# A change to a kernel

A Trainium2 kernel in Tile. Each change is traced through the code before it is run; then its result is given, and at the end why.

## The inputs

From the reference program:

~~~python
D_MODEL = 2048
BATCH = 1
SEQ = 256
DEPTH = 1
N_BRANCH = 4
BRANCH_W = 512
ML_HEADS = 4
ML_DQK = 64
ML_DV = 128
ML_CHUNK = 128
ML_CONV = 3
ATT_WINDOW = (128, 512, 2048)
ATT_DIL = (1, 4, 16)
ATT_NGROUP = 3
ATT_HEADS = 8
ATT_DH = 64
ATT_W = ATT_NGROUP * ATT_HEADS * ATT_DH
SG_CHUNK = 128
SG_GROUPS = 4
SG_DG = BRANCH_W // SG_GROUPS
POOL_WINDOWS = (2, 4, 8, 16)
POOL_DG = BRANCH_W // len(POOL_WINDOWS)
N_EGROUPS = 4
EXP_PER_GROUP = 8
N_EXPERTS = N_EGROUPS * EXP_PER_GROUP
TOP_K = 2
D_EXPERT = 512
MOE_BLOCK = 128
ALPHA = (2.0 * DEPTH) ** 0.25
BETA = (8.0 * DEPTH) ** -0.25
LN_EPS = 1e-5
NEG = -1e30
IN_SIZES = (ML_HEADS * ML_DQK, ML_HEADS * ML_DQK, ML_HEADS * ML_DV, ML_HEADS * ML_DV, 2 * 2 * ML_HEADS,
            ATT_W, ATT_W, ATT_W, BRANCH_W, BRANCH_W, BRANCH_W)
D_IN = sum(IN_SIZES)
IN_SPLITS = tuple(int(c) for c in np.cumsum(IN_SIZES)[:-1])
kernel_name = "hybrid_bidir_mlstm_dilattn_sgmlp_pool_hmoe"
_first_inputs = setup_inputs
~~~

The reference program's inputs, by name, type and shape:

~~~text
x: float32 [1, 256, 2048]
w_in: float32 [1, 2048, 7696]
ml_conv_w: float32 [1, 3, 512]
ml_gate_b: float32 [1, 2, 2, 4]
ml_norm_w: float32 [1, 512]
sg_ln_g: float32 [1, 512]
sg_ln_b: float32 [1, 512]
sg_w: float32 [1, 4, 128, 128]
sg_b: float32 [1, 4, 128]
pool_w: float32 [1, 4, 128, 128]
pool_scale: float32 [1, 512]
w_gate: float32 [1, 2048, 8192]
b_gate: float32 [1, 8192]
w_branch: float32 [1, 4, 512, 2048]
w_out: float32 [1, 2048, 2048]
ln1_g: float32 [1, 2048]
ln1_b: float32 [1, 2048]
w_router_group: float32 [1, 2048, 4]
b_router_group: float32 [1, 4]
w_router_expert: float32 [1, 2048, 32]
b_router_expert: float32 [1, 32]
w_exp_gate: float32 [1, 32, 2048, 512]
w_exp_up: float32 [1, 32, 2048, 512]
w_exp_down: float32 [1, 32, 512, 2048]
ln2_g: float32 [1, 2048]
ln2_b: float32 [1, 2048]
~~~

## The kernel

This version passes the check below. Parts that the changes do not touch are left out, as marked.

~~~python
from contextlib import ExitStack
from itertools import count
import concourse.bass as bass
import concourse.tile as tile
from concourse import mybir
from concourse.bass import ds
from concourse.masks import make_identity
from concourse._compat import with_exitstack
F32 = mybir.dt.float32
F32R = mybir.dt.float32r
I32 = mybir.dt.int32
BF = mybir.dt.bfloat16
AF = mybir.ActivationFunctionType
OP = mybir.AluOpType
AX = mybir.AxisListType.X
PSUM = bass.MemoryType.PSUM
P = 128
T = 256
D = 2048
KT = D // P
NB = 4
NE = 32
CAP = 64
DE = 512
ALPHA = 2.0 ** 0.25
EPS = 1e-5
NEG = -1e30
MQ, MV, MO, AQ, AK, AV, SU, SV, PP = 0, 512, 1024, 1552, 3088, 4624, 6160, 6672, 7184
KC = 2
RAWN, SPLN = 6, 3
IN_ORDER = [MQ, MV, MO, SU, SV, PP] + [c + 512 * g for c in (AV, AK, AQ) for g in range(3)]
MIXERS = 0, 2, 3, 1
RINGS, LATE, RESIDUAL = (5, 8, 3, 1, 1), 8, 3
TURN = (0, 5), (1, 8), (2, 1), (3, 1), (2, 2), (4, 1)
LAST = (0, 512), (512, 512), (1024, 512), (1536, 256), (1792, 256)
EARLY = 25, 40, 3
AHEAD = (0, 6, 12), (0, 6, 12), (0, 8), ()
WARM, START = 5, 40
@with_exitstack
def kernel_body(ctx: ExitStack, tc: tile.TileContext, a, out):
    nc = tc.nc
    V, S, G, PE = nc.vector, nc.scalar, nc.gpsimd, nc.tensor
    def pool(name, bufs=1, **kw):
        return ctx.enter_context(tc.tile_pool(name=name, bufs=bufs, **kw))
    loads_in_order = ExitStack()
    loads_in_order.enter_context(tc.manual_schedule(engines={mybir.EngineType.SP}))
# ... lines 47 to 50 left out
    splp = dense.enter_context(tc.tile_pool(name="splp", bufs=SPLN))
    rawp = dense.enter_context(tc.tile_pool(name="rawp", bufs=RAWN))
    bigm = dense.enter_context(tc.tile_pool(name="bigm", bufs=1))
    big = bigx.enter_context(tc.tile_pool(name="big", bufs=1))
    pacc = pool("pacc", 2, space=PSUM)
    psm = pool("psm", 4, space=PSUM)
    def big_tile(tag, dt, name):
        return big.tile([P, 4096], dt, tag=tag, name=name)
    def mid_tile(tag, dt, name):
        return bigm.tile([P, 12 * T if tag[-1] == "a" else 4 * T + 8], dt, tag=tag, name=name)
    def sm(name):
        return psm.tile([P, 512], F32, tag="sm", name=name)
    def acc2(name):
        return pacc.tile([P, 1024], F32, tag="acc", name=name)
    bg = []
    def tick():
        while bg:
            try:
                next(bg[0])
                return
            except StopIteration:
                bg.pop(0)
    def drain():
        while bg:
            tick()
    zeros = splp.tile([P, P], mybir.dt.bfloat16, tag="lo", name="zeros")
# ... lines 77 to 81 left out
    xl = big_tile("b2", F32R, "xl").rearrange("p (k t) -> p k t", k=KT)
    def split(hi, lo, src):
        S.activation(hi, src, AF.Copy)
        V.tensor_tensor(lo, src, hi.bitcast(F32), op=OP.subtract)
    def load_x(k0, n):
        r = rawp.tile([P, n, T], F32, tag="raw", name="xraw")
        nc.sync.dma_start(r, a["xT"].rearrange("(p k) t -> p k t", p=P)[:, k0:k0 + n])
        split(xh[:, k0:k0 + n], xl[:, k0:k0 + n], r)
    def load_split(view, k0, c0, xload=False):
        w = 512
        r = rawp.tile([P, KC, w], F32, tag="raw", name="wraw")
        h = splp.tile([P, KC, w], F32R, tag="hi", name="whi")
        l = splp.tile([P, KC, w], F32R, tag="lo", name="wlo")
# ... lines 95 to 100 left out
        if xload and k0 == KT - 2 * KC:
            started.append(G.tensor_copy(glob.tile([1, 1], F32, name="mark"), r[0:1, 0, 0:1]).ins)
# ... lines 103 to 121 left out
    def side_load(dst, src):
        with tc.issue_after(started[0]):
            nc.gpsimd.dma_start(dst, src)
    def next_block():
        while len(ready) < SPLN - 1:
            spec = next(blocks, None)
            if spec is None:
                break
            ready.append(load_split(*spec))
        return ready.pop(0)
# ... lines 132 to 174 left out
    ident = glob.tile([P, P], F32, name="ident")
    epsc = glob.tile([P, 1], F32, name="epsc")
    cols = glob.tile([P, 116], F32, name="cols")
# ... lines 178 to 181 left out
    wr = glob.tile([P, KT, 36], F32, name="wr")
    wrs = glob.tile([P, 2, 36], F32, name="wrs")
    g1k = glob.tile([P, KT], F32, name="g1k")
    b1k = glob.tile([P, KT], F32, name="b1k")
    rbias = glob.tile([1, 36], F32, name="rbias")
    def constants():
# ... lines 188 to 190 left out
        rows = rawp.tile([116, P], F32, tag="raw", name="rows")
# ... lines 192 to 198 left out
        pt = sm("pt_cols")
        PE.transpose(pt[:, :116], rows, ident[:116, :116])
        V.tensor_copy(cols, pt[:, :116])
    def router_constants():
# ... lines 203 to 210 left out
        ones = rawp.tile([P, P], F32, tag="raw", name="ones")
        G.memset(ones, 1.0)
        wtmp = rawp.tile([P, KT, 36], F32, tag="raw", name="wtmp")
# ... lines 214 to 219 left out
        pt = sm("pt_rs")
# ... lines 221 to 226 left out
    vap = pool_x.enter_context(tc.tile_pool(name="vap", bufs=1, side="right"))
    va = vap.tile([P, 3, 2, 512], F32, name="va")
    mixx = ExitStack()
    mix = mixx.enter_context(tc.tile_pool(name="mix", bufs=1, side="right"))
# ... lines 231 to 238 left out
    def conv_silu():
        for m in range(4):
            V.tensor_scalar(qk[:, m], qkp[:, m, 0:256], convw[:, m:m + 1], None, op0=OP.mult)
            for j in (1, 2):
                V.scalar_tensor_tensor(qk[:, m], qkp[:, m, j:j + 256], convw[:, 4 * j + m:4 * j + m + 1], qk[:, m],
                                       op0=OP.mult, op1=OP.add)
            yield
        S.activation(m5[:, 1032:2056], m5[:, 1032:2056], AF.Silu)
        V.tensor_scalar(m5[:, 1032:1544], m5[:, 1032:1544], 0.125, None, op0=OP.mult)
    NR = 64
    rt_ = lambda n: mix.tile([NR, T], F32, tag=n, name=n)
    gs = mix.tile([16, T], F32, name="gs")
    wgr = mix.tile([P, KT, 16], F32, name="wgr")
    wgs = mix.tile([P, KT, 48], F32R, name="wgs")
# ... lines 253 to 259 left out
        pg = sm("ps_gates")
# ... lines 261 to 267 left out
    acol = mix.tile([P, 2, NR], F32, name="acol")
    fcol = mix.tile([P, 2, NR], F32, name="fcol")
    def mlstm():
        zi, zf = rt_("zi"), rt_("zf")
        gb = mix.tile([NR, 2], F32, name="gb")
# ... lines 273 to 284 left out
        S.activation(e, e, AF.Exp, scale=-1.0)
        V.tensor_scalar(w, e, 1.0, None, op0=OP.add)
        yield
        S.activation(y, w, AF.Ln)
        V.tensor_scalar(w, w, 1.0, None, op0=OP.subtract)
        V.tensor_scalar(den, w, 0.0, None, op0=OP.is_equal)
        V.tensor_tensor(w, w, den, op=OP.add)
        yield
        V.tensor_tensor(y, y, den, op=OP.add)
        V.reciprocal(w, w)
        V.tensor_tensor(y, y, w, op=OP.mult)
        V.tensor_tensor(y, y, e, op=OP.mult)
        yield
        lf = den
        V.scalar_tensor_tensor(lf, zf, 0.0, y, op0=OP.min, op1=OP.subtract)
# ... lines 300 to 304 left out
        on = rt_("e")
        G.memset(on, 1.0)
        bc = rt_("w")
        V.tensor_tensor_scan(bc, on, fl2, 0.0, op0=OP.mult, op1=OP.add)
        aa = zi2
        V.tensor_tensor(aa, zi2, bc, op=OP.subtract)
        yield
        mm = rt_("y")
        V.tensor_tensor_scan(mm, aa, aa, 0.0, op0=OP.max, op1=OP.max)
        flr = rt_("fl2")
        V.tensor_tensor(flr, bc, mm, op=OP.add)
        S.activation(flr, flr, AF.Exp, scale=-1.0)
# ... lines 317 to 322 left out
        nm2 = mix.tile([P, T], F32R, name="nm2")
        twohot = mix.tile([P, NR], F32R, name="twohot")
# ... lines 325 to 333 left out
        stat = mix.tile([P, 8, 6], F32, name="stat")
        mv = mix.tile([P, 8, 2], F32, name="mv")
        sT, pT = {}, {}
        def weights(h, d):
            if d == 0:
# ... lines 339 to 343 left out
                sT[h] = mix.tile([P, 2, T], F32, tag="sT", name="sT", bufs=2)
# ... lines 345 to 348 left out
            for s in range(2):
                lo, hi = (s * P, T) if d == 0 else (0, (s + 1) * P)
                e1 = mix.tile([P, T], F32, tag="e1", name="e1", bufs=4)
# ... lines 352 to 359 left out
        def values(h, d):
# ... lines 361 to 368 left out
            for t in range(2):
                o = psn[:, t * 129:(t + 1) * 129]
                dn = mix.tile([P, 1], F32, tag="dn", name="dn", bufs=4)
# ... lines 372 to 389 left out
        rstd = mix.tile([P, 8], F32, name="rstd")
# ... lines 391 to 397 left out
        for h in range(4):
# ... lines 399 to 402 left out
            yt = mix.tile([P, T], F32, tag="yt", name="yt", bufs=2)
            V.scalar_tensor_tensor(yt, pt[:, :T], mlnw[:, h:h + 1], so[:, h], op0=OP.mult, op1=OP.mult)
            split(yh[:, 0, h], yl[:, 0, h], yt)
    sgw = mix.tile([P, 4, P], F32, name="sgw")
    sgr = {n: mix.tile([P, 512], F32, name=n) for n in ("sg_ln_g", "sg_ln_b", "sg_b")}
    def sg_constants():
        side_load(sgw, a["sg_wT"])
        for n, dst in sgr.items():
            r = rawp.tile([1, 512], F32, tag="raw", name="sgrow")
            side_load(r, a[n].rearrange("(o c) -> o c", o=1))
            G.partition_broadcast(dst, r)
            yield
    def spatial_gating():
        sstat = mix.tile([P, 2, 6], F32, name="sstat")
        smv = mix.tile([P, 2, 2], F32, name="smv")
        srs = mix.tile([P, 2], F32, name="srs")
# ... lines 419 to 429 left out
        for g in range(4):
# ... lines 431 to 433 left out
            yt = mix.tile([P, T], F32, tag="yt", name="yt", bufs=2)
# ... lines 435 to 439 left out
    pw = mix.tile([P, 4, P], F32, name="pw")
    pp = mix.tile([P, 4, 272], F32, name="pp")
    def pooling():
        ti = mix.tile([P, T], F32, name="ti")
        with tc.issue_after(started[0]):
            G.iota(ti, pattern=[[1, T]], base=0, channel_multiplier=0, allow_small_or_imprecise_dtypes=True)
        for g in range(4):
            h = 1 << g
            cnt = mix.tile([P, T], F32, tag="cnt", name="cnt")
            ct = mix.tile([P, T], F32, tag="ct", name="ct")
# ... lines 450 to 455 left out
            while w < 2 * h:
                n -= w
                nx = mix.tile([P, 272], F32, tag="win", name="win", bufs=2)
# ... lines 459 to 461 left out
            dd = mix.tile([P, T], F32, tag="ct", name="dd")
# ... lines 463 to 467 left out
            yt = mix.tile([P, T], F32, tag="yt", name="yt", bufs=2)
# ... lines 469 to 497 left out
    def v_rows(g, vT):
        for s in range(2):
            pt = sm("pt_v")
            for m in range(4):
                PE.transpose(pt[:, m * P:(m + 1) * P], vT[:, m, s * P:(s + 1) * P], ident)
            S.activation(va[:, g, s], pt, AF.Copy)
            yield
    for g in range(3):
        ps = dense_T(KT, xh, xl)
        vT = rawp.tile([P, 4, T], F32, tag="raw", name="vT")
# ... lines 508 to 513 left out
    att = attx.enter_context(tc.tile_pool(name="att", bufs=1, side="right", reuse_waits="tile"))
    jrow = att.tile([P, T], F32, name="jrow")
    nd = att.tile([P, 2, 512], F32, name="nd")
    icol = att.tile([P, 2], F32, name="icol")
    def distances():
# ... lines 519 to 521 left out
        pt = sm("pt_j")
# ... lines 523 to 527 left out
        for s in range(2):
            dist = att.tile([P, T], F32, tag="yta", name="dist", bufs=2)
# ... lines 530 to 534 left out
            dint = att.tile([P, P], I32, tag="dint", name="dint", bufs=2)
            V.tensor_copy(dint, dist[:, s * P:(s + 1) * P])
            for g, msk in ((1, 3), (2, 15)):
                o = nd[:, s, T + P * (g - 1):T + P * g]
                dm = att.tile([P, P], I32, tag="dint", name="dm", bufs=2)
                V.tensor_scalar(dm, dint, msk, None, op0=OP.bitwise_and)
                dmf = att.tile([P, P], F32, tag="sc", name="dmf", bufs=2)
# ... lines 542 to 548 left out
    qa, ka = (bigm.tile([P, 12, T], F32, tag=tag, name=nm) for tag, nm in (("m5a", "qa"), ("m6a", "ka")))
    q2 = [bigm.tile([P, 3, T], F32R, tag=tag, name="q2") for tag in ("m5b", "m6b")]
    k2 = att.tile([P, 2, 3, 2, T], F32R, name="k2")
# ... lines 552 to 561 left out
    def attention():
        sc, pT = {}, {}
        def parts(hp):
            S.activation(q2[0], qa[:, hp:12:4], AF.Copy)
            G.tensor_tensor(q2[1], qa[:, hp:12:4], q2[0].bitcast(F32), op=OP.subtract)
            for j in range(2):
                pr = slice(64 * j, 64 * j + 64)
                S.activation(k2[pr, 0, :, j], ka[pr, hp:12:4], AF.Copy)
                G.tensor_tensor(k2[pr, 1, :, j], ka[pr, hp:12:4], k2[pr, 0, :, j].bitcast(F32), op=OP.subtract)
        def scores(hp, s):
# ... lines 572 to 581 left out
            for j in range(2):
                slope = 2.0 ** (-(2 * hp + j + 1) / 3.0)
                t = att.tile([P, 512], F32, tag="sc", name="sc", bufs=2)
# ... lines 585 to 588 left out
                st = att.tile([P, 4], F32, tag="st", name="st", bufs=4)
# ... lines 590 to 594 left out
        def turn(hp, s, j):
            if s == 0:
                pT[hp, j] = att.tile([P, 2, 512], F32, tag="pT", name="pT", bufs=3)
            ptp = sm("pt_p")
            for b in range(4):
                PE.transpose(ptp[:, b * P:(b + 1) * P], sc[hp, s, j][:, b * P:(b + 1) * P], ident)
            S.activation(pT[hp, j][:, s], ptp, AF.Copy)
        def outputs(hp):
            po = sm("ps_o")
            blocks = [(0, 0, None), (0, 1, None)] + [(g, s, s) for g in (1, 2) for s in range(2)]
            for i, (g, kt, s) in enumerate(blocks):
                b = kt if g == 0 else g + 1
                for j in range(2):
                    h = 2 * hp + j
                    pr = slice(64 * j, 64 * j + 64)
                    o = po[pr, :T].rearrange("p (s q) -> p s q", s=2) if s is None else po[pr, s * P:(s + 1) * P]
                    src = pT[hp, j][:, :, b * P:(b + 1) * P] if s is None else pT[hp, j][:, s, b * P:(b + 1) * P]
                    PE.matmul(o, va[:, g, kt, 64 * h:64 * h + 64], src, start=(i == 0), stop=(i >= 4),
                              skip_group_check=True)
            yt = att.tile([P, T], F32, tag="yta", name="yta", bufs=2)
# ... lines 615 to 618 left out
        yield
        for i in range(len(units) + 1):
            if i < len(units):
                scores(*units[i])
                yield
                if i % 2 and i < 7:
                    parts(units[i][0] + 1)
            if i:
# ... lines 627 to 629 left out
                if i % 2 == 0:
                    outputs(units[i - 1][0])
                    yield
    rings, x1p, xk_p, ys_p, xe_p, hs_p, ex_p = [], [], [], [], [], [], []
    w1v = a["w_exp_gate"].rearrange("e (p k) f -> e p (k f)", p=P)
    w3v = a["w_exp_up"].rearrange("e (p k) f -> e p (k f)", p=P)
    w2v = a["w_exp_down"].rearrange("e (p k) c -> e p k c", p=P)
    def expert_loads():
        for p in range(NE // 2):
            for wv in (w1v, w3v):
                for k0 in range(0, KT, 4):
                    for j in range(2):
                        yield wv[2 * p + j][:, k0 * DE:(k0 + 4) * DE]
            if p == NE // 2 - 1:
                for c, w in LAST:
                    for j in range(2):
                        yield w2v[2 * p + j][:, :, c:c + w]
# ... lines 647 to 653 left out
    def places():
        turn = [i for i in TURN for i in [i[0]] * i[1]]
        index = (i for i in count() if i not in (15, 19, 20))
        slot = lambda i: rings[i].tile([P, 2048], F32, tag="er", name="er")
        for i in turn:
            n = next(index)
            if n == 16:
                yield 15, ys_p[0].tile([P, 2048], F32, tag="ys", name="er_ys")
            yield n, slot(i)
        for s in range(2):
            yield 19 + s, x1p[0].tile([P, D], F32, tag=f"x1{s}", name="er_x1")
        while True:
            for i in turn:
                yield next(index), slot(i)
    place = places()
    def prefetch():
        i, t = next(place)
        src = loads[i]
        nc.sync.dma_start(t if len(src.shape) == 2 else t[:, :src.shape[1] * src.shape[2]].rearrange("p (k c) -> p k c", k=src.shape[1]), src)
        loaded[i] = t
    def eload():
        while used[0] not in loaded:
            prefetch()
        used[0] += 1
        return loaded.pop(used[0] - 1)
    def early():
        for i in range(EARLY[1]):
            if i >= EARLY[0] and (i - EARLY[0]) % EARLY[2] == 0:
                prefetch()
            yield
    def quarters(t):
        return [t[:, q * 4 * T:(q + 1) * 4 * T].rearrange("p (k t) -> p k t", k=4) for q in range(t.shape[1] // (4 * T))]
    bg.append(attention())
    gat = att
    for db in range(4):
        mer = gat.tile([P, 4 * T], F32, tag="mer", name="mer")
        for i, n in enumerate(MIXERS):
            ps = dense_T(KT, xh, xl)
            sig = gat.tile([P, 4 * T], F32, tag="sig", name="sig")
            for m in range(4):
                e = n * 16 + db * 4 + m
                S.activation(sig[:, m * T:(m + 1) * T], ps[:, m * T:(m + 1) * T], AF.Sigmoid, bias=bgate[:, e:e + 1])
            if db == 0 and n == 1:
                drain()
            ps = dense_T(4, yh[:, n], yl[:, n])
            if i == 0:
                V.tensor_tensor(mer, sig, ps, op=OP.mult)
            else:
                V.tensor_tensor(sig, sig, ps, op=OP.mult)
                V.tensor_tensor(mer, mer, sig, op=OP.add)
# ... lines 704 to 707 left out
        if db == 0:
            attx.close()
            pool_x.close()
            rings.append(pool("ring_e", RINGS[0], side="right", reuse_waits="tile"))
            gatx = ExitStack()
            gat = gatx.enter_context(tc.tile_pool(name="gat", bufs=1, side="right", reuse_waits="tile"))
        if db == 2:
            bg.append(early())
    drain()
    gatx.close()
    bigx.close()
    x1p.append(pool("x1p", side="right", reuse_waits="tile"))
    rings.append(pool("ring_a", RINGS[1], side="right", reuse_waits="tile"))
    x1 = [x1p[0].tile([P, D], F32, tag=f"x1{s}", name="x1") for s in range(2)]
    def bcast_row(dst, src, row):
        nc.gpsimd.dma_start(row, src.rearrange("(o c) -> o c", o=1))
        G.partition_broadcast(dst, row)
    stat = glob.tile([P, 2, 5, 6], F32, name="lstat")
    def ln_stats(s):
        mv = glob.tile([P, 2], F32, tag="lmv", name="lmv", bufs=2)
        rs = glob.tile([P, 2], F32, tag="lrs", name="lrs", bufs=2)
        V.bn_aggr(mv, stat[:, s, 0:4])
        S.activation(rs[:, 0:1], mv[:, 1:2], AF.Sqrt, bias=epsc)
        V.reciprocal(rs[:, 0:1], rs[:, 0:1])
        V.scalar_tensor_tensor(rs[:, 1:2], mv[:, 0:1], -1.0, rs[:, 0:1], op0=OP.mult, op1=OP.mult)
        return mv, rs
    wrp = ExitStack()
    wrt = wrp.enter_context(tc.tile_pool(name="wrt", bufs=1))
    wr2 = wrt.tile([P, 12, 72], F32R, name="wr2")
    split(wr2[:, :, 0:36], wr2[:, :, 36:72], wr[:, 0:12])
    stack = glob.tile([72, 36], F32, name="stack")
    V.tensor_tensor(stack, ident[0:72, 0:36], ident[0:72, 36:72], op=OP.add)
    pl, pl2 = sm("ps_lg"), sm("ps_lg2")
    last = [None]
    def router_products(c):
        yield
        for j in range(0, 4, 2):
            pt = sm("pt_x1")
            for i in range(2):
                for s in range(2):
                    k = 4 * c + j + i
                    PE.transpose(pt[:, i * T + s * P:i * T + (s + 1) * P], x1[s][:, k * P:(k + 1) * P], ident)
            xt = rawp.tile([P, 2, 2, T], F32R, tag="raw", name="x1T")
            split(xt[:, 0], xt[:, 1], pt.rearrange("p (k t) -> p k t", k=2))
# ... lines 752 to 757 left out
        if c == 2:
            S.activation(glob.tile([P, 1], F32, tag="warm", name="warm"), stat[:, 0, 2, 1:2], AF.Sqrt, bias=epsc, scale=0.0)
            lgt = rawp.tile([72, T], F32, tag="raw", name="lgt")
            S.activation(lgt, pl2[0:72, :T], AF.Copy)
            yield
            for s in range(2):
                PE.matmul(pl[:, 36 * s:36 * s + 36], lgt[:, s * P:(s + 1) * P], stack, start=(s == 0), stop=False,
                          skip_group_check=True)
    def last_router_products(s):
        pt = sm("pt_x1")
        for i in range(4):
            PE.transpose(pt[:, i * P:(i + 1) * P], x1[s][:, (12 + i) * P:(13 + i) * P], ident)
        xt = splp.tile([P, 512], F32, tag="lo", name="x1T")
        S.activation(xt, pt, AF.Copy)
        for i in range(4):
            last[0] = PE.matmul(pl[:, 36 * s:36 * s + 36], xt[:, i * P:(i + 1) * P], wr[:, 12 + i],
                                start=False, stop=(i == 3), skip_group_check=True)
    for c in range(4):
        cc = slice(512 * c, 512 * (c + 1))
        for s in range(2):
            nc.gpsimd.dma_start(x1[s][:, cc], a["x"][s * P:(s + 1) * P, cc])
        ps = dense_N(KT, mh, ml, lambda k0: prefetch() if k0 in AHEAD[c] else None, halves=c == 3)
        for s in range(2):
            V.scalar_tensor_tensor(x1[s][:, cc], x1[s][:, cc], ALPHA, ps[s] if c == 3 else ps[:, 512 * s:512 * (s + 1)],
                                   op0=OP.mult, op1=OP.add)
            V.bn_stats(stat[:, s, c], x1[s][:, cc])
            if c == 3:
                last_router_products(s)
        if c < 3:
            bg.append(router_products(c))
    wrp.close()
    mvs, rss = zip(*(ln_stats(s) for s in range(2)))
    dense.close()
    xk_p.append(pool("xkp", reuse_waits="tile"))
    ys_p.append(pool("ysp", reuse_waits="tile"))
    rings.append(pool("ring_b", RINGS[2], reuse_waits="tile"))
    xe_p.append(pool("xep", reuse_waits="tile"))
    hs_p.append(pool("hsp", reuse_waits="tile"))
    for i, n in enumerate(RINGS[3:]):
        rings.append(pool(f"ring_c{i}", n, reuse_waits="tile"))
    rt = pool("rt", 1, reuse_waits="tile")
    ex_p.append(pool("ex", 1, reuse_waits="tile"))
    iv = rt.tile([P, NE], F32, name="iv")
    i64 = rt.tile([P, CAP], F32, name="i64")
    onesb = rt.tile([P, P], BF, name="onesb")
    upper = rt.tile([P, P], BF, name="upper")
    G.iota(iv, pattern=[[1, NE]], base=-64, channel_multiplier=0, allow_small_or_imprecise_dtypes=True)
    G.iota(i64, pattern=[[1, CAP]], base=1, channel_multiplier=0, allow_small_or_imprecise_dtypes=True)
    G.memset(onesb, 1.0)
    G.affine_select(upper, onesb, pattern=[[1, P]], compare_op=OP.is_gt, fill=0.0, base=0, channel_multiplier=-1)
    lg = rt.tile([P, 2, 36], F32, name="lg")
    for s in range(2):
        V.scalar_tensor_tensor(lg[:, s], pl[:, s * 36:(s + 1) * 36], rss[s][:, 0:1], wrs[:, 1], op0=OP.mult, op1=OP.add)
    xk = xk_p[0].tile([P, 2, KT, P], F32, name="xk")
    for k in range(0, KT, 4):
        for s in range(2):
            S.activation(xk[:, s, k:k + 4], x1[s].rearrange("p (q k) -> p k q", k=KT)[:, k:k + 4], AF.Identity,
                         bias=rss[s][:, 1:2], scale=rss[s][:, 0:1])
    r1 = lambda n: rt.tile([P, 2, 1], F32, name=n)
    def first_max(src, n, nm):
        mx, ix = r1("mx" + nm), r1("ix" + nm)
        eq = rt.tile([P, 2, n], F32, name="eq" + nm)
        V.tensor_reduce(mx, src, axis=AX, op=OP.max)
        for s in range(2):
            V.scalar_tensor_tensor(eq[:, s], src[:, s], mx[:, s], iv[:, :n], op0=OP.is_equal, op1=OP.mult)
        V.tensor_reduce(ix, eq, axis=AX, op=OP.min)
        return mx, ix
    products_in_order = ExitStack()
    products_in_order.enter_context(tc.manual_schedule(engines={mybir.EngineType.PE}))
    wrf = wr.rearrange("p k c -> p (k c)")
    junk = sm("junk")
    for i in range(WARM):
        PE.matmul(junk, wrf[:, 0:P], wrf[:, 0:512], start=True, stop=True)
    def keep_clock(t):
        PE.matmul(junk[0:2 * NE], t.rearrange("p s e -> p (s e)"), wrf[:, 0:512], start=True, stop=True)
    gmx, gix = first_max(lg[:, :, 0:4], 4, "g")
    gneg = rt.tile([P, 2, 4], F32, name="gneg")
    for s in range(2):
        V.tensor_scalar(gneg[:, s], iv[:, :4], gix[:, s], NEG, op0=OP.not_equal, op1=OP.mult)
    le = rt.tile([P, 2, NE], F32, name="le")
    V.tensor_tensor(le.rearrange("p s (g e) -> p s g e", g=4), lg[:, :, 4:36].rearrange("p s (g e) -> p s g e", g=4),
                    gneg[:, :, :, None].to_broadcast([P, 2, 4, 8]), op=OP.add)
    keep_clock(le)
    mx1, ix1 = first_max(le, NE, "a")
    oh1 = rt.tile([P, 2, NE], F32, name="oh1")
    V.tensor_tensor(oh1, iv[:, None, :].to_broadcast([P, 2, NE]), ix1.to_broadcast([P, 2, NE]), op=OP.is_equal)
    keep_clock(oh1)
    le2 = rt.tile([P, 2, NE], F32, name="le2")
    V.scalar_tensor_tensor(le2, oh1, 4.0 * NEG, le, op0=OP.mult, op1=OP.add)
    keep_clock(le2)
    mx2, ix2 = first_max(le2, NE, "b")
    asg = rt.tile([P, 2, NE], BF, name="asg")
    for s in range(2):
# ... lines 851 to 855 left out
    pos = rt.tile([P, 2, NE], F32, name="pos")
    V.scalar_tensor_tensor(pos.rearrange("p s e -> p (s e)"), pp_[:, 0:64], 1.0, asg.rearrange("p s e -> p (s e)"),
                           op0=OP.add, op1=OP.mult)
    wts = rt.tile([P, 2, NE], F32, name="wts")
    cnt = rt.tile([1, NE + 1], I32, name="cnt")
    def route_weights():
        pe4 = rt.tile([P, 2, 4], F32, name="pe4")
        V.tensor_tensor(pe4, lg[:, :, 0:4], gmx.to_broadcast([P, 2, 4]), op=OP.subtract)
        S.activation(pe4, pe4, AF.Exp)
        psel = r1("psel")
        V.tensor_reduce(psel, pe4, axis=AX, op=OP.add)
        V.reciprocal(psel, psel)
        ex, w1s, w2s = r1("ex"), r1("w1s"), r1("w2s")
        V.tensor_tensor(ex, mx2, mx1, op=OP.subtract)
        S.activation(ex, ex, AF.Exp)
        V.tensor_scalar(w1s, ex, 1.0, None, op0=OP.add)
        V.reciprocal(w1s, w1s)
        V.tensor_tensor(w2s, ex, w1s, op=OP.mult)
        V.tensor_tensor(w1s, w1s, psel, op=OP.mult)
        V.tensor_tensor(w2s, w2s, psel, op=OP.mult)
# ... lines 876 to 879 left out
        for s in range(2):
            PE.matmul(pc[:, 0:NE], onesb, asg[:, s], start=(s == 0), stop=(s == 1))
        V.tensor_copy(cnt[:, 0:NE], pc[0:1, 0:NE])
        V.tensor_reduce(cnt[:, NE:NE + 1], pc[0:1, 0:NE], axis=AX, op=OP.max)
    lnrow = wrf[0:16, 0:512]
    for j, k in enumerate(("ln1_g", "ln1_b", "ln2_g", "ln2_b")):
        nc.gpsimd.dma_start(lnrow[4 * j:4 * j + 4], a[k].rearrange("(m c) -> m c", c=512))
    def ln_row(r):
        pg = sm("ps_ln")
        PE.matmul(pg, ident[:16, r:r + 1].to_broadcast([16, P]), lnrow, start=True, stop=True)
        return pg
    gb2 = [], []
    b2 = a["ln2_b"].rearrange("(o c) -> o c", o=1)
    def ln2_scale():
        while len(loads) - 1 not in loaded:
            prefetch()
        for b in gb2:
            b.append(next(place)[1])
        nc.sync.dma_start(gb2[1][0], b2.to_broadcast([P, D]))
        for c in range(4):
            S.activation(gb2[0][0][:, 512 * c:512 * (c + 1)], ln_row(8 + c), AF.Copy)
            yield
    def residual():
        for c in range(4):
            cc = slice(512 * c, 512 * (c + 1))
            pg = ln_row(c)
            for s in range(2):
                pr = sm("ps_r")
                V.scalar_tensor_tensor(pr.rearrange("p (q k) -> p q k", k=KT),
                                       xk[:, s, :, 32 * c:32 * (c + 1)].rearrange("p k q -> p q k"), ALPHA,
                                       pg.rearrange("p (q k) -> p q k", k=KT), op0=OP.mult, op1=OP.mult)
                V.tensor_tensor(acc[s][:, cc], acc[s][:, cc], pr, op=OP.add)
            yield
            pg = ln_row(4 + c)
            for s in range(2):
                V.scalar_tensor_tensor(acc[s][:, cc], pg, ALPHA, acc[s][:, cc], op0=OP.mult, op1=OP.add)
            yield
    def affine(i, o, src, k):
        if i % 2:
            return S.activation(o, src, AF.Identity, bias=b1k[:, k:k + 1], scale=g1k[:, k:k + 1])
        return V.tensor_scalar(o, src, g1k[:, k:k + 1], b1k[:, k:k + 1], op0=OP.mult, op1=OP.add)
    def late_block(e, b):
        pcol = ex_p[0].tile([P, 2, 2], F32, tag="pcol", name="pcol")
        V.tensor_scalar(pcol[:, 0, :, None], pos[:, :, ds(e, 1)], float(b * CAP), None, op0=OP.subtract)
        V.tensor_copy(pcol[:, 1, :, None], wts[:, :, ds(e, 1)])
        oh = ex_p[0].tile([P, 2, CAP], F32, tag="oh", name="oh_l", bufs=2)
        ow = ex_p[0].tile([P, 2, CAP], F32, tag="ow", name="ow_l")
        for s in range(2):
            V.tensor_scalar(oh[:, s], i64, pcol[:, 0, s:s + 1], None, op0=OP.is_equal)
            V.tensor_scalar(ow[:, s], oh[:, s], pcol[:, 1, s:s + 1], None, op0=OP.mult)
        xe = rings[2].tile([P, KT, CAP], F32, tag="er", name="xe_l")
        for k in range(0, KT, 8):
            pd = sm("ps_dl")
            for j in range(8):
                for s in range(2):
                    PE.matmul(pd[:, j * CAP:(j + 1) * CAP], xk[:, s, k + j], oh[:, s], start=(s == 0), stop=(s == 1))
            for j in range(8):
                affine(k // 8, xe[:, k + j], pd[:, j * CAP:(j + 1) * CAP], k + j)
        gu = acc2("gu_l")
        for wv, o0 in ((w1v, 0), (w3v, 512)):
            for k0 in range(0, KT, 2):
                wt = rings[2].tile([P, 1024], F32, tag="er", name="er_l")
                nc.sync.dma_start(wt, wv[ds(e, 1), :, k0 * DE:(k0 + 2) * DE].rearrange("e p f -> (e p) f"))
                for k in range(2):
                    PE.matmul(gu[:CAP, o0:o0 + 512], xe[:, k0 + k], wt[:, k * DE:(k + 1) * DE],
                              start=(k0 + k == 0), stop=(k0 + k == KT - 1))
        hst = hs_p[0].tile([P, 2, DE], F32, tag="hs", name="hs_l")
        hs = hst[:, 0]
        S.activation(hs[:CAP], gu[:CAP, 0:512], AF.Silu)
        V.tensor_tensor(hs[:CAP], hs[:CAP], gu[:CAP, 512:1024], op=OP.mult)
        hsk = hs[:CAP].rearrange("p (f k) -> p k f", k=4)
        pt = sm("pt_l")
        for k in range(4):
            PE.transpose(pt[:, k * CAP:(k + 1) * CAP], hsk[:, k], ident[:CAP, :CAP])
        hT = hst[:, 1, :4 * CAP].rearrange("p (k c) -> p k c", k=4)
        V.tensor_copy(hT.rearrange("p k c -> p (k c)"), pt[:, :4 * CAP])
        pt = sm("pt_l2")
        for s in range(2):
            PE.transpose(pt[:CAP, s * P:(s + 1) * P], ow[:, s], ident)
        cb = ex_p[0].tile([P, 2 * P], F32, tag="cb", name="cb_l")
        V.tensor_copy(cb[:CAP], pt[:CAP, :2 * P])
        for hf in range(2):
            py = acc2("py_l")
            for k in range(4):
                wt = rings[2].tile([P, 1024], F32, tag="er", name="er_l")
                nc.sync.dma_start(wt, w2v[ds(e, 1), :, k, hf * 1024:(hf + 1) * 1024].rearrange("e p c -> (e p) c"))
                for c in range(2):
                    PE.matmul(py[:CAP, c * 512:(c + 1) * 512], hT[:, k], wt[:, c * 512:(c + 1) * 512],
                              start=(k == 0), stop=(k == 3))
            ys = rings[2].tile([P, 1024], F32, tag="er", name="ys_l")
            V.tensor_copy(ys[:CAP], py[:CAP])
            for s in range(2):
                for c in range(2):
                    pc = sm("ps_cl")
                    PE.matmul(pc, cb[:CAP, s * P:(s + 1) * P], ys[:CAP, c * 512:(c + 1) * 512], start=True, stop=True)
                    o = acc[s][:, hf * 1024 + c * 512:hf * 1024 + (c + 1) * 512]
                    V.tensor_tensor(o, o, pc, op=OP.add)
    def dispatch(p):
        oh = ex_p[0].tile([P, 2, 2, CAP], F32, tag="oh", name="oh", bufs=2)
        eg = slice(2 * p, 2 * p + 2)
        V.tensor_tensor(oh, i64[:, None, None, :].to_broadcast([P, 2, 2, CAP]),
                        pos[:, :, eg, None].to_broadcast([P, 2, 2, CAP]), op=OP.is_equal)
        xe = xe_p[0].tile([P, KT, 2, CAP], F32, tag="xe", name="xe")
        return xe, oh
    def dispatch_part(p, k):
        xe, oh = keep[p]
        pd = sm("ps_d")
        for j in range(4):
            for s in range(2):
                PE.matmul(pd[:, j * P:(j + 1) * P], xk[:, s, k + j], oh[:, s].rearrange("p e c -> p (e c)"),
                          start=(s == 0), stop=(s == 1))
        for j in range(4):
            affine(k // 4, xe[:, k + j].rearrange("p e c -> p (e c)"), pd[:, j * P:(j + 1) * P], k + j)
    def gate_up(p, beside):
        gu = acc2("gu")
        for i, o0 in enumerate((0, 512)):
            for k0 in range(0, KT, 2):
                for f in beside.get(8 * i + k0 // 2, ()):
                    f()
                xe = keep[p][0]
                if k0 % 4 == 0:
                    wt = [eload() for j in range(2)]
                for k in range(k0, k0 + 2):
                    for j in range(2):
                        PE.matmul(gu[64 * j:64 * j + 64, o0:o0 + 512], xe[:, k, j],
                                  wt[j][:, k % 4 * DE:(k % 4 + 1) * DE], start=(k == 0), stop=(k == KT - 1))
        hst = hs_p[0].tile([P, 2, DE], F32, tag="hs", name="hs")
        hs = hst[:, 0]
        S.activation(hs, gu[:, 0:512], AF.Silu)
        V.tensor_tensor(hs, hs, gu[:, 512:1024], op=OP.mult)
        return hst
    def turn_hidden(hst):
        hT = hst[:, 1].rearrange("p (k c) -> p k c", k=4)
        hsk = hst[:, 0].rearrange("p (f k) -> p k f", k=4)
        pt = sm("pt_hs")
        for k in range(4):
            PE.transpose(pt[:, k * P:(k + 1) * P], hsk[:, k], ident)
        S.activation(hT.rearrange("p k c -> p (k c)"), pt, AF.Copy)
        return hT
    def turn_places(p):
        oh = keep[p][1]
        pt = sm("pt_oh")
        ohf = [oh[:, s].rearrange("p e c -> p (e c)") for s in range(2)]
        for s in range(2):
            PE.transpose(pt[:, s * P:(s + 1) * P], ohf[s], ident)
        for s in range(2):
            PE.matmul(pt[:, 2 * P:2 * P + 2], ohf[s], wts[:, s, 2 * p:2 * p + 2], start=(s == 0), stop=(s == 1),
                      skip_group_check=True)
        cb = ex_p[0].tile([P, 2 * P], F32R, tag="cb", name="cb")
        V.tensor_copy(cb, pt[:, :2 * P])
        ws = ex_p[0].tile([P, 1], F32, tag="ws", name="ws", bufs=2)
        for j in range(2):
            V.tensor_copy(ws[64 * j:64 * j + 64], pt[64 * j:64 * j + 64, 2 * P + j:2 * P + j + 1])
        return cb, ws
    def weighed(src, ws, t):
        yh, yl = t[:, 0, 0:src.shape[1]], t[:, 1, 0:src.shape[1]]
        S.activation(yh, src, AF.Copy, scale=ws)
        V.scalar_tensor_tensor(yl, src, ws, yh.bitcast(F32), op0=OP.mult, op1=OP.subtract)
        return yh, yl
    def combine(c, ys, cb, w=512, first=False, last=False):
        pcs = []
        for s in range(2):
            pcs.append(sm("ps_c")[:, 0:w])
            for i in range(2):
                PE.matmul(pcs[s], cb[:, s * P:(s + 1) * P], ys[i], start=(i == 0), stop=(i == 1))
        for s in range(2):
            o = acc[s][:, c:c + w]
            if first:
                V.tensor_copy(o, pcs[s])
            else:
                V.tensor_tensor(o, o, pcs[s], op=OP.add)
            if last:
                V.bn_stats(stat[:, s, LAST.index((c, w))], o)
    def down(hT):
        py = [acc2("py") for hf in range(2)]
        for k in range(4):
            wt = [eload() for j in range(2)]
            for c in range(4):
                for j in range(2):
                    PE.matmul(py[c // 2][64 * j:64 * j + 64, c % 2 * 512:(c % 2 + 1) * 512], hT[:, k, 64 * j:64 * j + 64],
                              wt[j][:, c * 512:(c + 1) * 512], start=(k == 0), stop=(k == 3))
        return [py[c // 2][:, c % 2 * 512:(c % 2 + 1) * 512] for c in range(4)]
    def down_last(hT, cb, ws):
        before = None
        for i, (c, w) in enumerate(LAST):
            py = acc2("py")
            wt = [eload() for j in range(2)]
# ... lines 1067 to 1070 left out
            if before is not None:
                combine(*before, last=True)
            before = c, weighed(py[:, 0:w], ws, ys[:, i % 2]), cb, w
        combine(*before, last=True)
    NP = NE // 2
    keep = {}
    keep[0] = dispatch(0)
    pending = []
    def finish():
        combine(*pending.pop(0))
    acc = ys = None
    for p in range(NP):
        if p == LATE:
            most = nc.values_load(cnt[0:1, NE:NE + 1], min_val=0, max_val=T)
        last = p == NP - 1
        beside = {1: [finish], 2: [finish]} if p else {i: [lambda k=k: dispatch_part(0, k) for k in ks]
                                                       for i, ks in ((0, (0, 4)), (2, (8,)), (4, (12,)))}
        if p == 0:
            beside[6] = [route_weights]
        if p == RESIDUAL:
            res = residual()
            beside |= {i: [lambda: next(res)] for i in range(4, 12)}
        if last:
            scale2 = ln2_scale()
            beside |= {i: [lambda: next(scale2)] for i in (10, 12, 14, 15)}
        hst = gate_up(p, beside)
        if last:
            S.activation(glob.tile([P, 1], F32, tag="warm", name="warm2"), hst[:, 0, 0:1], AF.Sqrt, bias=epsc, scale=0.0)
            hT = turn_hidden(hst)
            cb, ws = turn_places(p)
            down_last(hT, cb, ws)
            break
        keep[p + 1] = dispatch(p + 1)
        dispatch_part(p + 1, 0)
        dispatch_part(p + 1, 4)
        hT = turn_hidden(hst)
        cb, ws = turn_places(p)
        dispatch_part(p + 1, 8)
        py = down(hT)
        if p == 0:
            ys = ys_p[0].tile([P, 2, 2, 512], F32R, tag="ys", name="ys")
            acc = [x1p[0].tile([P, D], F32, tag=f"x1{s}", name="acc") for s in range(2)]
        dispatch_part(p + 1, 12)
        for c in range(2):
            combine(512 * c, weighed(py[c], ws, ys[:, c]), cb, first=(p == 0))
        pending += [(512 * c, weighed(py[c], ws, ys[:, c - 2]), cb, 512, p == 0) for c in (2, 3)]
    products_in_order.close()
    lmv = ex_p[0].tile([P, 2, 2], F32, name="lmv")
    lrs = ex_p[0].tile([P, 2], F32, name="lrs")
    lnb = ex_p[0].tile([P, 2], F32, name="lnb")
    def ln2_stats():
        for s in range(2):
            V.bn_aggr(lmv[:, s], stat[:, s])
        S.activation(lrs, lmv[:, :, 1], AF.Sqrt, bias=epsc)
        V.reciprocal(lrs, lrs)
        V.scalar_tensor_tensor(lnb, lmv[:, :, 0], -1.0, lrs, op0=OP.mult, op1=OP.mult)
    ln2_stats()
    loads_in_order.close()
    with tc.If(most > CAP):
        with tc.For_i(0, NE) as e:
            n = nc.values_load(cnt[0:1, ds(e, 1)], min_val=0, max_val=T)
            for b in range(1, T // CAP):
                with tc.If(n > b * CAP):
                    late_block(e, b)
        for s in range(2):
            for i, (c, w) in enumerate(LAST):
                V.bn_stats(stat[:, s, i], acc[s][:, c:c + w])
        ln2_stats()
    ctx.enter_context(tc.manual_schedule(engines={mybir.EngineType.DVE, mybir.EngineType.Pool, mybir.EngineType.SP}))
    for i, pooled in ((0, 0), (1, 1), (2, 0), (5, 1), (3, 0), (4, 0), (7, 0), (6, 0)):
        s, c = divmod(i, 4)
        cc = slice(512 * c, 512 * (c + 1))
        g2, bb2 = (t[0][:, cc] for t in gb2)
        o = acc[s][:, cc]
        if pooled:
            S.activation(o, o, AF.Identity, bias=lnb[:, s:s + 1], scale=lrs[:, s:s + 1])
            G.tensor_tensor(o, o, g2, op=OP.mult)
            G.tensor_tensor(o, o, bb2, op=OP.add)
        else:
            V.scalar_tensor_tensor(o, o, lmv[:, s, 0:1], g2, op0=OP.subtract, op1=OP.mult)
            V.scalar_tensor_tensor(o, o, lrs[:, s:s + 1], bb2, op0=OP.mult, op1=OP.add)
        nc.sync.dma_start(out[s * P:(s + 1) * P, cc], o)
_SAME = ["w_in", "ml_conv_w", "ml_gate_b", "ml_norm_w", "sg_ln_g", "sg_ln_b", "sg_b", "pool_w", "pool_scale", "w_gate",
         "b_gate", "w_branch", "w_out", "ln1_g", "ln1_b", "w_router_group", "b_router_group", "w_router_expert",
         "b_router_expert", "w_exp_gate", "w_exp_up", "w_exp_down", "ln2_g", "ln2_b"]
def _layout(inputs):
    import numpy as _np
    arr = {n: _np.asarray(inputs[n])[0] for n in _SAME}
    arr["sg_b"] = arr["sg_b"].reshape(-1)
    x = _np.asarray(inputs["x"])[0]
    arr["x"] = x
    arr["xT"] = x.T
    arr["sg_wT"] = _np.asarray(inputs["sg_w"])[0].transpose(2, 0, 1)
    return {n: _np.ascontiguousarray(v) for n, v in arr.items()}
def kernel(**inputs):
    import numpy as _np
    import concourse.bacc as _bacc
    import concourse.tile as _tile
    from concourse import mybir as _mybir
    from concourse.bass_utils import run_bass_kernel_spmd as _run
    nc = _bacc.Bacc("TRN2", target_bir_lowering=False, num_devices=1)
    arrays, args = {}, {}
    for name, v in _layout(inputs).items():
        arrays[f"in_{name}_dram"] = v
        args[name] = nc.dram_tensor(f"in_{name}_dram", v.shape, _mybir.dt.from_np(v.dtype), kind="ExternalInput").ap()
    out = nc.dram_tensor("out_0_dram", (T, D), F32, kind="ExternalOutput").ap()
    with _tile.TileContext(nc, schedule_with_timeline_sim=True) as tc:
        kernel_body(tc, args, out)
    r = _run(nc, [arrays], core_ids=[0])
    return r.results[0]["out_0_dram"].reshape(1, T, D)
~~~

## The check

Each version is built for the chip and then run in the instruction-level simulator with its race detector on. The run must end, and the outputs must be finite and agree with the reference within bounds. A version can fail by a data race, a semaphore race, a deadlock, NaN or inf, wrong values, a read of memory that it has not written, or a refusal by the build. The simulator fills memory that was never written with NaN and refuses most reads of bytes that still belong to an earlier tile. Tile gives a tile its slot at its first write; tiles of one tag take their slots in the order in which the code first writes them, while other ready work may be reordered; a deadlock over slots is found when the kernel is built. The race detector takes semaphore waits and drains, with what follows from them, as order. Queue order serves between TensorE's matmuls and transposes, except in the row-tile case below; on another engine it does not order a compute instruction's write after an earlier compute instruction's read, whatever the distance. It also counts as data races, when nothing orders them, two engines on one PSUM bank and 32-partition quadrant, reads included; two matmuls from different row tiles of one tiling mode into one bank and quadrant; and two Pool instructions in which different Q7 cores both read or both write the same 16 partitions, the cores being counted from each operand's start partition. A wait on an engine's compute instruction covers its earlier compute instructions. Most reads of SBUF or PSUM bytes last written under another tensor's name are refused, padding included.

## Change 1, to the kernel above

~~~diff
--- before.py
+++ after.py
@@ -888,17 +888,22 @@
         pg = sm("ps_ln")
         PE.matmul(pg, ident[:16, r:r + 1].to_broadcast([16, P]), lnrow, start=True, stop=True)
         return pg
-    gb2 = [], []
-    b2 = a["ln2_b"].rearrange("(o c) -> o c", o=1)
     def ln2_scale():
         while len(loads) - 1 not in loaded:
             prefetch()
-        for b in gb2:
-            b.append(next(place)[1])
-        nc.sync.dma_start(gb2[1][0], b2.to_broadcast([P, D]))
+        raw, hi, g2 = (next(place)[1] for i in range(3))
+        rows2.extend([hi[0:6, :].bitcast(F32R), g2])
+        for i in range(6):
+            nc.gpsimd.dma_start(raw[i:i + 1], a["ln2_b" if i % 2 else "ln2_g"].rearrange("(o c) -> o c", o=1))
+        sel = ex_p[0].tile([8, 1], F32, name="sel")
+        V.scalar_tensor_tensor(sel, ident[0:8, 2:3], -1.0, ident[0:8, 3:4], op0=OP.mult, op1=OP.subtract)
         for c in range(4):
-            S.activation(gb2[0][0][:, 512 * c:512 * (c + 1)], ln_row(8 + c), AF.Copy)
-            yield
+            cc = slice(512 * c, 512 * (c + 1))
+            S.activation(g2[:, cc], ln_row(8 + c), AF.Copy)
+            S.activation(rows2[0][:, cc], raw[0:6, cc], AF.Copy)
+            V.scalar_tensor_tensor(rows2[0][:, cc], hi[0:6, cc], sel[0:6], raw[0:6, cc], op0=OP.mult, op1=OP.add)
+            yield
+    rows2 = []
     def residual():
         for c in range(4):
             cc = slice(512 * c, 512 * (c + 1))
@@ -1036,6 +1041,10 @@
         S.activation(yh, src, AF.Copy, scale=ws)
         V.scalar_tensor_tensor(yl, src, ws, yh.bitcast(F32), op0=OP.mult, op1=OP.subtract)
         return yh, yl
+    def scale_last(c, w):
+        for s in range(2):
+            o = acc[s][:, c:c + w]
+            V.tensor_tensor(o, o, rows2[1][:, c:c + w], op=OP.mult)
     def combine(c, ys, cb, w=512, first=False, last=False):
         pcs = []
         for s in range(2):
@@ -1050,6 +1059,8 @@
                 V.tensor_tensor(o, o, pcs[s], op=OP.add)
             if last:
                 V.bn_stats(stat[:, s, LAST.index((c, w))], o)
+        if last and (c, w) != LAST[-1]:
+            scale_last(c, w)
     def down(hT):
         py = [acc2("py") for hf in range(2)]
         for k in range(4):
@@ -1078,12 +1089,23 @@
     pending = []
     def finish():
         combine(*pending.pop(0))
+    def late_places():
+        while pending:
+            finish()
+        with tc.If(most > CAP):
+            with tc.For_i(0, NE) as e:
+                n = nc.values_load(cnt[0:1, ds(e, 1)], min_val=0, max_val=T)
+                for b in range(1, T // CAP):
+                    with tc.If(n > b * CAP):
+                        late_block(e, b)
     acc = ys = None
     for p in range(NP):
         if p == LATE:
             most = nc.values_load(cnt[0:1, NE:NE + 1], min_val=0, max_val=T)
         last = p == NP - 1
-        beside = {1: [finish], 2: [finish]} if p else {i: [lambda k=k: dispatch_part(0, k) for k in ks]
+        if p == LATE + 2:
+            late_places()
+        beside = {i: [finish] for i in range(1, 1 + len(pending))} if p else {i: [lambda k=k: dispatch_part(0, k) for k in ks]
                                                        for i, ks in ((0, (0, 4)), (2, (8,)), (4, (12,)))}
         if p == 0:
             beside[6] = [route_weights]
@@ -1115,40 +1137,34 @@
             combine(512 * c, weighed(py[c], ws, ys[:, c]), cb, first=(p == 0))
         pending += [(512 * c, weighed(py[c], ws, ys[:, c - 2]), cb, 512, p == 0) for c in (2, 3)]
     products_in_order.close()
+    loads_in_order.close()
     lmv = ex_p[0].tile([P, 2, 2], F32, name="lmv")
     lrs = ex_p[0].tile([P, 2], F32, name="lrs")
     lnb = ex_p[0].tile([P, 2], F32, name="lnb")
-    def ln2_stats():
-        for s in range(2):
-            V.bn_aggr(lmv[:, s], stat[:, s])
-        S.activation(lrs, lmv[:, :, 1], AF.Sqrt, bias=epsc)
-        V.reciprocal(lrs, lrs)
-        V.scalar_tensor_tensor(lnb, lmv[:, :, 0], -1.0, lrs, op0=OP.mult, op1=OP.mult)
-    ln2_stats()
-    loads_in_order.close()
-    with tc.If(most > CAP):
-        with tc.For_i(0, NE) as e:
-            n = nc.values_load(cnt[0:1, ds(e, 1)], min_val=0, max_val=T)
-            for b in range(1, T // CAP):
-                with tc.If(n > b * CAP):
-                    late_block(e, b)
-        for s in range(2):
-            for i, (c, w) in enumerate(LAST):
-                V.bn_stats(stat[:, s, i], acc[s][:, c:c + w])
-        ln2_stats()
-    ctx.enter_context(tc.manual_schedule(engines={mybir.EngineType.DVE, mybir.EngineType.Pool, mybir.EngineType.SP}))
-    for i, pooled in ((0, 0), (1, 1), (2, 0), (5, 1), (3, 0), (4, 0), (7, 0), (6, 0)):
+    col = ex_p[0].tile([P, 2, 6], F32R, name="col")
+    G.memset(col.bitcast(F32), 1.0)
+    G.memset(col[:, :, 5].bitcast(F32), 0.0)
+    for s in range(2):
+        V.bn_aggr(lmv[:, s], stat[:, s])
+    S.activation(lrs, lmv[:, :, 1], AF.Sqrt, bias=epsc)
+    scale_last(*LAST[-1])
+    V.reciprocal(lrs, lrs)
+    V.scalar_tensor_tensor(lnb, lmv[:, :, 0], -1.0, lrs, op0=OP.mult, op1=OP.mult)
+    V.tensor_copy(col[:, :, 0:3:2], lnb[:, :, None].to_broadcast([P, 2, 2]))
+    V.tensor_tensor(col[:, :, 4], lnb, col[:, :, 0].bitcast(F32), op=OP.subtract)
+    pt = sm("pt_col")
+    for s in range(2):
+        PE.transpose(pt[:6, s * P:(s + 1) * P], col[:, s].bitcast(F32), ident)
+    lhs = hs_p[0].tile([P, 2 * P], F32R, tag="hs", name="lhs")
+    V.tensor_copy(lhs[:6], pt[:6, 0:2 * P])
+    ctx.enter_context(tc.manual_schedule(engines={mybir.EngineType.DVE, mybir.EngineType.SP}))
+    for i in range(8):
         s, c = divmod(i, 4)
         cc = slice(512 * c, 512 * (c + 1))
-        g2, bb2 = (t[0][:, cc] for t in gb2)
+        pg = sm("ps_b")
+        PE.matmul(pg, lhs[:6, s * P:(s + 1) * P], rows2[0][:, cc], start=True, stop=True)
         o = acc[s][:, cc]
-        if pooled:
-            S.activation(o, o, AF.Identity, bias=lnb[:, s:s + 1], scale=lrs[:, s:s + 1])
-            G.tensor_tensor(o, o, g2, op=OP.mult)
-            G.tensor_tensor(o, o, bb2, op=OP.add)
-        else:
-            V.scalar_tensor_tensor(o, o, lmv[:, s, 0:1], g2, op0=OP.subtract, op1=OP.mult)
-            V.scalar_tensor_tensor(o, o, lrs[:, s:s + 1], bb2, op0=OP.mult, op1=OP.add)
+        V.scalar_tensor_tensor(o, o, lrs[:, s:s + 1], pg, op0=OP.mult, op1=OP.add)
         nc.sync.dma_start(out[s * P:(s + 1) * P, cc], o)
 _SAME = ["w_in", "ml_conv_w", "ml_gate_b", "ml_norm_w", "sg_ln_g", "sg_ln_b", "sg_b", "pool_w", "pool_scale", "w_gate",
          "b_gate", "w_branch", "w_out", "ln1_g", "ln1_b", "w_router_group", "b_router_group", "w_router_expert",
~~~

### Trace

**Step 1, the hunks.**
- `ln2_scale`: `gb2` and the broadcast load of `b2` go. Three `er` places are drawn (`raw, hi, g2`), six one-row DMAs go to `raw[0:6]` on the Pool queue, a tile `sel` [8,1] comes from `ex_p`, and `hi[0:6]` is built through an F32R view.
- `scale_last` is new: `acc[s][:, c:c+w]` is multiplied by `g2`.
- `combine`: it calls `scale_last` for every piece of `LAST` but the final one.
- `late_places` is new: it drains `pending`, then emits the If/For_i block. It is called at p == 10, inside the PE and SP manual schedules. `beside` follows `len(pending)`.
- The tail: statistics are taken once; `col` [P,2,6], `pt_col`, and `lhs` (tag "hs") are added; eight F32R matmuls of K=6 follow, then one DVE operation per piece. The Pool path goes.

**Step 2, places.** Loads per pair are 16+8=24, and 26 for the last, if the omitted `w2` branch gives 8 as `down` consumes. That makes 386, indices 0–385. Three sit outside the rings, so the ring positions are 0–382. `TURN` has 5+8+1+1+2+1=18 entries. Positions 383, 384 and 385 modulo 18 are 5, 6 and 7, all in ring 1 (8 slots). They follow positions 365–367, which are loads 368, 369 and 370: up weights k0=0 (both j) and k0=4 (j=0).

**Step 3, can the third place deadlock?** The first `next(scale2)` runs at key 10, before `wt = [eload() ...]` for k0=4. Loads 368 and 369 are consumed at keys 8 and 9, but 370 is read only at keys 10 and 11, later in the code. First writes run raw (DMA), g2 (ACT), hi (ACT), so `hi` takes the slot of 370. Its write waits for PE matmuls that follow `ln_row(8)` in PE's fixed order. Those matmuls need xe, load 370 and gu, none of which depends on `hi`. `ps_ln` is freed by the g2 activation, whose slot is free after key 9. ACT and DVE have no fixed order here, so `hi` may be delayed. The chain ends: no cycle.

The loads drawn by `while len(loads) - 1 not in loaded` reuse positions no later than 364, which is load 367, consumed by key 7. SP does not block either.

**Step 4, values of the row block.** Raw rows are g,b,g,b,g,b. `sel` = −ident[:,2]−ident[:,3], which is −1 on partitions 2 and 3 and 0 elsewhere. `hi` first holds rounded raw; then `hi*sel + raw` gives rows gh, bh, gl, bl, gh, bh. `hi` is finite, so zero times it is harmless. The operand reads `hi[0:6, cc]` were written through a bitcast of the same tile in the line above, so the name agrees. Only partitions 0–5 are read, and all six DMAs write them. The output coincides exactly with in0, element by element. All SBUF inputs start at partition 0, which meets the Trainium skill's VectorE rule on two inputs in one quadrant.

**Step 5, the columns.** `col` starts at 1, with column 5 at 0. Columns 0 and 2 become rounded lnb, and column 4 the remainder. The product is lh·gh + bh + lh·gl + bl + ll·gh + 0, which is lnb·g + b up to negligible terms. With acc already multiplied by g, `o*lrs + pg` = (o−mean)·rstd·g + b. The arithmetic agrees with layer norm. The transpose writes rows 0–5 of `pt`, `tensor_copy` reads only `pt[:6]`, and the matmul only `lhs[:6]`. Every byte is written. `lhs` needs 1024 bytes of a 4096-byte hs slot. The two memsets start on the same partition, so the Q7 cores match.

**Step 6, statistics against scaling.** In `combine`, both `bn_stats` precede `scale_last`, so unscaled data are measured. Is the in-place write after the `bn_stats` read ordered on DVE? It is a tracked write-after-read on the same tile, for which the framework makes the waits; queue order is not relied on. For the final piece (1792, 256), `scale_last(*LAST[-1])` comes in the tail after the statistics. Each column is scaled once: five pieces cover 2048. All four g2 chunks are emitted by key 15, before `down_last`. Lines 1067 to 1070 are left out and are not guessed at.

**Step 7, the moved late block: data.** `most` is loaded at p=8 and used at 10. Flushing `pending` completes acc for p=9, and `beside` then becomes {} at p=10, so nothing pops an empty list; at p=15 there are again two. The residual was added at p=3, and later pairs add on top, so the order of sums does not matter. Statistics follow all additions, which makes removal of the second `ln2_stats` sound. `pos`, `wts` and `xk` are ready and still live.

**Step 8, the moved block: slots.** `xe(10)` and `oh(10)` are live across the If. `xe_l` lies in ring 2, so `xe_p` is not touched. Tag "oh" has two slots: one is held by `oh(10)`, and the slot of `oh(9)` is free after `turn_places(9)`. Each `oh_l` therefore uses one slot in turn, as `pcol` with one buffer already does. cb(9) is released by the flush, hs after `down(9)`, and the two `py` tiles by `weighed`.

Is ring 2 blocked by prefetched loads? Ahead of the loop there are 5+8=13 prefetches; afterwards `eload` draws on demand, so at p=10 every emitted load has its readers before the block. `xe_l` plus two weight slots suffice. SP and PE code order inside the block is load, then product, with no reversal. No cycle appears.

**Step 9, the block inside manual schedules.** Formerly both schedules were closed before the If. Does fixed order contradict the block? An If is one unit, and SP and PE have their instructions in that code order, so the unit has a consistent position. How the builder treats the combination is not shown; no printed line gives a refusal.

**Step 10, the tail.** `loads_in_order.close()` precedes the new SP schedule. Eight `ps_b` tiles rotate over four banks, each freed by the DVE operation in order. That operation has one PSUM input. Matmul operands are both F32R, with outputs of 512 columns in one bank. `sel` and `col` add about 96 bytes; the total cannot be formed from the printed lines.

**Step 11, weighing.** No fault was followed to a failure. The riskiest new access is the `hi` write in the slot of load 370, closed by PE products at keys 10 and 11 that need nothing from it. The control block inside fixed schedules remains an unproved builder point. The forecast is a pass.

Verdict before the run: it passes the check (chance of passing: 70 in 100).

### Result

The version deadlocked.

~~~text
DeadlockException: Deadlock detected!
Tile oh_l_13351 (needed by I-13320, BassTileConditionalBlock from kernel.py::1095) is waiting for a slot of tag 'oh' of pool 'ex' (bufs=2); only 1 of that tag's slots is held (by oh_13159), but this control-flow block can't start until as many are free as its body uses.
If the tiles on a line above must be live at the same time, raise bufs= for their tag or give some of them another tag.
  line 1193, in kernel: with _tile.TileContext(nc, schedule_with_timeline_sim=True) as tc:
~~~

## Trying a fix

The message says that the block at line 1095, `with tc.If(most > CAP)`, waits for tag `oh` of pool `ex`: `bufs=2`, one slot held by `oh_13159`. `range(1, T // CAP)` emits `late_block` three times, each with an `oh_l`, so the block needs both slots free at its start. Step 8 counted one slot used in turn. The change calls `late_places` at p == 10, after p = 9 ran `dispatch(10)`; `keep[10]` holds its `oh` until `turn_places(10)`, which follows the block in PE's fixed order. Formerly the block stood after the last pair, with no `oh` live. The repair tried here keeps `oh_l` off this tag. Unused columns 256 to 511 of the late block's `hs` tile hold its 128 columns without new space; the other printed tags of the body are free at p == 10.

~~~diff
--- before.py
+++ after.py
@@ -928,5 +928,6 @@
         V.tensor_scalar(pcol[:, 0, :, None], pos[:, :, ds(e, 1)], float(b * CAP), None, op0=OP.subtract)
         V.tensor_copy(pcol[:, 1, :, None], wts[:, :, ds(e, 1)])
-        oh = ex_p[0].tile([P, 2, CAP], F32, tag="oh", name="oh_l", bufs=2)
+        hst = hs_p[0].tile([P, 2, DE], F32, tag="hs", name="hs_l")
+        oh = hst[:, 1, 4 * CAP:6 * CAP].rearrange("p (s c) -> p s c", s=2)
         ow = ex_p[0].tile([P, 2, CAP], F32, tag="ow", name="ow_l")
         for s in range(2):
@@ -949,5 +950,4 @@
                     PE.matmul(gu[:CAP, o0:o0 + 512], xe[:, k0 + k], wt[:, k * DE:(k + 1) * DE],
                               start=(k0 + k == 0), stop=(k0 + k == KT - 1))
-        hst = hs_p[0].tile([P, 2, DE], F32, tag="hs", name="hs_l")
         hs = hst[:, 0]
         S.activation(hs[:CAP], gu[:CAP, 0:512], AF.Silu)
~~~

The body no longer draws `oh`, so `oh(10)` may stay live across the block. Its `hs` slot is free once `down(9)` has read `hT`, and the next late block waits only for products of the one before. `hT` takes columns 0 to 255, `oh` 256 to 383, so nothing overlaps and no byte is added. What remains is a second fault hidden so far: the block inside the fixed PE and SP orders, or the space for `sel` and `col`. Chance of passing: 72 in 100.

The patched version passed the check.

The run confirms that `late_block` without a draw on tag `oh` builds and passes; the patched version was not run on a chip. The patch cures the fault and keeps the moved block, but gives up the two-slot rotation of `oh_l`. In the forecast, "waits only for products" is too narrow: `hst` is released after its ACT and DVE accesses too, and `pcol` and `ow_l` still have one buffer each. Whether a third `oh` slot would cure it is not shown: the three calls draw three `oh_l` tiles, and the body might then use all three slots while `oh(10)` holds one.

## Why change 1 failed

The deciding rule comes from the message: "this control-flow block can't start until as many are free as its body uses". The block's release of slots inside its body does not lower that demand. Before the change the If stood after the pair loop, when every dispatch tile had been read, so nothing outside held a slot that the body wanted.

On a chip. The build stops while the instructions are being ordered, so no program exists and nothing reaches a chip.

The trace in hindsight. Step 8 went wrong. It counted correctly that one of the two slots is held by `oh(10)`, then said "Each `oh_l` therefore uses one slot in turn". That treats the block's tiles as if they took slots one by one. Step 9 itself took the If as one unit, but the slot count was not redone on that footing.

Step 8's closing "No cycle appears" rests on that count and falls with it. Recounting steps 2 and 3 gives the same place numbers.

To carry over. When a control-flow block moves into a loop that keeps tiles live across it, compare for each shared tag the free slots at entry with the slots the whole body uses, counting the unrolled calls up to the tag's `bufs`, not the one tile live at a time.
